# A change to a kernel

A Trainium2 kernel in raw Bass. Each change is traced through the code before it is run; then its result is given, and at the end why.

## The inputs

From the reference program:

~~~python
D_MODEL = 1024
BATCH = 1
SEQ = 512
DEPTH = 1
HEAD_DIM = 64
RET_HEADS = 8
DSA_HEADS = 8
RET_WIDTH = RET_HEADS * HEAD_DIM
DSA_WIDTH = DSA_HEADS * HEAD_DIM
MIX_WIDTH = RET_WIDTH + DSA_WIDTH
IDX_HEADS = 8
IDX_DIM = 64
TOPK_MAX = 256
RET_CHUNK = 128
Q_BLOCK = 128
D_FF = 2816
CONV_WIDTH = 3
ROPE_THETA = 10000.0
EPS = 1e-6
IN_SIZES = (RET_WIDTH, RET_WIDTH, RET_WIDTH, RET_WIDTH,
            DSA_WIDTH, HEAD_DIM, HEAD_DIM,
            IDX_HEADS * IDX_DIM, IDX_DIM, IDX_HEADS)
IN_WIDTH = 4 * RET_WIDTH + DSA_WIDTH + 2 * HEAD_DIM + IDX_HEADS * IDX_DIM + IDX_DIM + IDX_HEADS
DEPTH_2 = 2
N_A_LAYERS = DEPTH_2 // 2
N_B_LAYERS = DEPTH_2 - N_A_LAYERS
HGRN_EXPAND = 128
HGRN_HEADS = D_MODEL // HGRN_EXPAND
HGRN_DK = HGRN_EXPAND
HGRN_DV = D_MODEL // HGRN_HEADS
HGRN_D_KEY = HGRN_HEADS * HGRN_DK
HGRN_D_VAL = HGRN_HEADS * HGRN_DV
HGRN_CHUNK = 64
NSA_HEADS = 16
NSA_KV_HEADS = 4
NSA_GROUP = NSA_HEADS // NSA_KV_HEADS
N_BRANCH = 3
CMP_BLOCK = 32
def setup_inputs(seed=0):
    out = dict(first_inputs(seed))
    for name, value in second_inputs(seed + 1).items():
        if name != "x":
            out[name + "_2"] = value
    return out
def setup_inputs(seed=0):
    import zlib
    import numpy as np
    out = dict(_drawn_inputs(seed))
    spreads = {}
    factors = {'mix_norm_post': 3.308,
     'ffn_norm_pre': 3.174,
     'ffn_norm_post': 4.669,
     'conv_b': 6.691,
     'ada_b_2': 3.399,
     'norm_mix_2': 8.0,
     'norm_ffn_2': 8.0,
     'hgrn_out_norm_2': 8.0,
     'kv_ada_b_2': 8.0,
     'kv_norm_2': 27.059,
     'nsa_k_norm_2': 25.988,
     'cmp_pos_2': 30.129,
     'nsa_q_norm_2': 27.963}
    for name, (base, spread) in spreads.items():
        noise = np.random.default_rng([zlib.crc32(name.encode()), seed]).standard_normal(out[name].shape)
        drawn = base * np.exp(spread * noise) if base else spread * noise
        out[name] = __import__('jax').numpy.asarray(drawn.astype(out[name].dtype))
    for name, factor in factors.items():
        out[name] = (out[name] * factor).astype(out[name].dtype)
    return out
~~~

## The kernel

This version passes the check below. Parts that the changes do not touch are left out, as marked.

~~~python
from contextlib import ExitStack
import numpy as np
import concourse.bass as bass
from concourse import mybir
F32 = mybir.dt.float32
F32R = mybir.dt.float32r
I8 = mybir.dt.int8
ALU = mybir.AluOpType
ACT = mybir.ActivationFunctionType
AX = mybir.AxisListType.X
P = 128
S = 512
NT = S // P
# ... lines 14 to 21 left out
NEG = -1e30
# ... lines 23 to 27 left out
NSA_H, NSA_KV, GROUP = 16, 4, 4
NCMP = 31
# ... lines 30 to 32 left out
HALF = 512
# ... lines 34 to 37 left out
def shape_constants():
# ... lines 39 to 48 left out
    same = (p[:, None] < HD) == (p[None, :] < HD)
# ... lines 50 to 60 left out
    cmp_bias = np.where(end[None, None, :] <= t[:, :, None], 0.0, NEG)
# ... lines 62 to 64 left out
def build(nc, io, out):
    ctx = ExitStack()
    with ctx:
        def sb(name, shape, dt=F32):
            return ctx.enter_context(nc.sbuf_tensor(name, shape, dt))
        def sem(name):
            return ctx.enter_context(nc.semaphore(name))
        ps = ctx.enter_context(nc.psum_tensor("ps", [P, 8, HALF], F32))
# ... lines 73 to 101 left out
        stat = sb("stat", [P, 256])
        fac = sb("fac", [P, 96])
# ... lines 104 to 106 left out
        eps = sb("eps", [P, 1])
        c_act = sb("c_act", [P, KT])
        best = sb("best", [P, 3, 8])
        ident = small[:, 0:128]
        rope_t = small[:, 128:512].rearrange("p (k t d) -> p k t d", k=3, t=NT)
        strip = small[:, 512:1024]
        cmp_bias = small[:, 1024:1148].rearrange("p (t c) -> p t c", t=NT)
        row_valid = small[:, 1148:1152]
# ... lines 115 to 120 left out
            return got
        bank_full = [sem(f"bank_full{b}") for b in range(8)]
        bank_free = [sem(f"bank_free{b}") for b in range(8)]
        landed = [sem(f"landed{r}") for r in range(2 * RING)]
        names = """ident_in consts_in x_in0 x_in1 x_in2 x_in3 vec_rows_in rows_in out_norm_in cmp_pos_in row_in out_done c_act_done ones_done norm_rms xn_ready
            mod_ready rope_done rope_mul kk_roped ret_tab_in ret_carried ret_scaled decayed rel_used picked ret_square ret_rms mixed_ready p_ready
            pv_done y_rms y_sq act_step dve_step hid_gate hid_done sg_done f_abs f_done logf_done k_done
# ... lines 128 to 134 stand in the diff
            if bank is None:
                bank = turn[0]
                turn[0] = (bank + 1) % 8
            assert key not in bank_use, key
            bank_use[key] = (bank, bank_fills[bank], bank_frees[bank])
            bank_fills[bank] += counted
            bank_frees[bank] += 1
        FULL, FREE = bank_full, bank_free
        def open_bank(key):
            b, _, free = bank_use[key]
            if free > 0:
                nc.tensor.wait_ge(FREE[b], free)
            return ps[:, b]
        def filled(eng, key):
            b, fill, _ = bank_use[key]
            eng.wait_ge(FULL[b], fill + 1)
            return ps[:, b]
        def full(key):
            return FULL[bank_use[key][0]]
        def free(key):
            return FREE[bank_use[key][0]]
        def evacuated(eng, key):
            b, _, f = bank_use[key]
            eng.wait_ge(FREE[b], f + 1)
        def own_order(eng, own):
            count = [0]
            def step(ins):
                ins.then_inc(own, 1)
                count[0] += 1
            def after(but=0):
                if count[0] > but:
                    eng.wait_ge(own, count[0] - but)
# ... lines 167 to 181 left out
        def columns(w, c0, n, at=0, width=None):
# ... lines 183 to 214 left out
        def ada_unit(m, j):
            unit(("ada", m, j), columns(ADA_W[m], j * HALF, HALF), ("sem", "acc_done", ADA_N[(m, j)] + 1),
                 ("sem", "acc_half", ADA_N[(m, j)] + 1))
# ... lines 218 to 380 left out
        Q_CHUNKS = [(t, j) for j in range(2) for t in reversed(range(NT))]
# ... lines 382 to 385 left out
        for step in PREP:
            if step[0] == "q":
                plan_bank(("nT", step[1], 0))
                plan_bank(("nT", step[1], 1))
            else:
                plan_bank(step if len(step) > 1 else step[0])
        for kv in range(2):
# ... lines 393 to 399 stand in the diff
            if 1 <= i <= len(GROUPS):
                plan_bank(("cT", i - 1), 4 + i % 2)
            if i >= 2:
                plan_bank(("cO", i - 2), 6 + i % 2)
        NSA_GROUPS = [(t, kp, br) for t in reversed(range(NT)) for kp in range(2) for br in range(2)]
        plan_attention("nsa", 8 * len(NSA_GROUPS), lambda i: (NSA_GROUPS[i // 8][0] + 1) * P)
# ... lines 406 to 424 left out
        iw = fac[:, 64:96].rearrange("p (t h) -> p t h", t=NT)
# ... lines 426 to 440 left out
        def ada_held(m, j):
            for i, held in ada_down.items():
                if (m, j) in held:
                    return ftmp[:, (2, 3, 0, 1)[held.index((m, j))]]
# ... lines 445 to 468 left out
        qn_t = h_t
# ... lines 470 to 478 left out
        kc_t = small2[:, 0:256].rearrange("p (c q i) -> p c q i", c=2, q=2)
# ... lines 480 to 486 left out
        cp = n_raw[:, 512:1024].rearrange("p (j h c) -> p j h c", j=2, h=8)
        cpt = n_raw[:, 1024:1536].rearrange("p (j q n) -> p j q n", j=2, q=2)
        n_tmp = n_raw[:, 3072:4096].rearrange("p (j n) -> p j n", j=2)
        n_ot = n_raw[:, 4096:5120].rearrange("p (j n) -> p j n", j=2)
        gates = n_hkv[:, 3072:3264].rearrange("p (t g) -> p t g", t=NT)
# ... lines 492 to 494 left out
        vec_at, at = {}, 0
# ... lines 496 to 529 left out
        def nsa_unit(i):
            t, kp, br = NSA_GROUPS[i // 8]
            g, ko = (i % 8) // 2, i % 2
            n = (t + 1) * P
            r = rows_of(ko)
            return dict(q=qr_t[r, kp * 4 + g, t * P:(t + 1) * P], k=k_t[r, 2 * br + kp, 0:n], n=n,
                        bias=strip[:, 3 * P - t * P:],
                        v=lambda b: v_nsa[:, b, br, kp * P + ko * HD:kp * P + (ko + 1) * HD], slot=ko * 4 + g)
# ... lines 538 to 543 stand in the diff
            if i == 0:
                eng.wait_ge(s["hid_done"], k + 1)
            else:
                evacuated(eng, ("up", i, k // 2, 2 + k % 2))
        def tok_keys(name):
            return [(u, t, (name, u, t)) for u in range(2) for t in range(NT)]
        def down_keys(i):
# ... lines 551 to 610 left out
        def _(pool):
            g = nc.gpsimd
            g.memset(ones[:, :], 1.0).then_inc(s["ones_done"], 1)
            g.memset(av_tok[:, NT], 0.0).then_inc(s["zero_done"], 1)
            def load_row(src, i, n):
                pool.dma_start(row[:, i, :], src.partition_broadcast(P)).then_inc(s["row_in"], 16)
            def load_gate(m):
                pool.wait_ge(s["x_ready_v"], STAGE_DONE[m])
                pool.dma_start(row[:, m % 2, :], io["ada_b_2"][m, 2 * D:3 * D].partition_broadcast(P)).then_inc(s[f"gate_row_in{m % 2}"], 16)
            for i, (name, t) in enumerate([(name, t) for name in ROPED if name != "kk" for t in range(NT)]):
                n = NT * ROPED.index(name) + t
                if (name, t) == ("rk", 0):
                    for h in range(4, RH):
                        evacuated(pool, ("index", NT - 1, h))
# ... lines 625 to 629 left out
                g.tensor_tensor(o, rope_a[:, n % 2], rope_b[:, n % 2], ALU.add).then_inc(s["rope_done"], 1)
# ... lines 631 to 633 left out
            for h in range(RH):
                evacuated(pool, ("ret_s", h))
                w = ret_sT[h].rearrange("p (t n) -> p t n", t=NT)
                g.tensor_tensor(w, w, ret_causal.unsqueeze(1).broadcast_to([P, NT, P]), ALU.mult).then_inc(s["decayed"], 1)
# ... lines 638 to 643 left out
            for u in range(2):
                for t in range(NT):
                    evacuated(pool, ("hg", u, t))
                    w = sg_half[u][:, t].rearrange("p (h d) -> p h d", h=4)
                    g.tensor_tensor(w, w, out_norm[:, :].unsqueeze(1).broadcast_to([P, 4, P]), ALU.mult).then_inc(s["sg_done"], 1)
# ... lines 649 to 653 left out
            for j in range(3):
                gain = qk_norm[:, j, :].rearrange("p (q d) -> p q d", q=2)
                cos, sin, nsin = [rope_t[:, i] for i in range(3)]
                for q in range(2):
                    g.tensor_tensor(rope_g[:, j, :, 32 * q:32 * q + 32], cos, gain[:, q:q + 1].broadcast_to([P, NT, HD // 2]), ALU.mult)\
                        .then_inc(s["tables_done"], 1)
                g.tensor_tensor(rope_g[:, j, :, 64:96], nsin, gain[:, 1:2].broadcast_to([P, NT, HD // 2]), ALU.mult).then_inc(s["tables_done"], 1)
# ... lines 661 to 666 stand in the diff
            pool.wait_ge(s["keys_zero"], 1)
            for i in range(len(NSA_GROUPS)):
                t, kp, br = NSA_GROUPS[i]
                evacuated(pool, ("nsa", "B", i))
                if i >= 1:
                    pool.wait_ge(s["nsa_added"], i)
                w = nsa_tok[:, t, kp * 512:(kp + 1) * 512]
                g.tensor_tensor(w, w, n_tmp[:, i % 2], ALU.add).then_inc(s["nsa_added"], 1)
        @block.scalar
        def _(act):
# ... lines 677 to 685 left out
            def x_part_ready(stage, t, half):
                act.wait_ge(s["x_ready_v"], X_DONE[stage, t, half])
            def sqrt_table():
                step(a.activation(stat[:, 224:225], eps[:, :], ACT.Sqrt))
            def x_rms(i, t):
                if i:
                    x_part_ready(i - 1, t, 1)
                step(a.activation(XN[i][:, t], x_tok[:, t], ACT.Square, accum_out=stat[:, t:t + 1]))
                after()
                a.activation(stat[:, 4 + t:5 + t], stat[:, t:t + 1], ACT.Sqrt, scale=1.0 / D, bias=eps[:, :]).then_inc(s["norm_rms"], 1)
            def x_half_square(i, t, half):
# ... lines 697 to 699 left out
                step(a.activation(XN[i][:, t, f], x_tok[:, t, f], ACT.Square, accum_out=stat[:, at:at + 1]))
                after()
                if half == 0:
                    step(a.activation(stat[:, 12 + t:13 + t], stat[:, t:t + 1], ACT.Identity, scale=1.0 / D, bias=eps[:, :]))
                else:
                    a.activation(stat[:, 4 + t:5 + t], stat[:, at:at + 1], ACT.Sqrt, scale=1.0 / D, bias=stat[:, 12 + t:13 + t])\
                        .then_inc(s["norm_rms"], 1)
            def y_square(stage, t, half):
                p = filled(act, part_key(stage, half, t))
                at = (16, 28)[half] + t
                step(a.activation(junk[:, 0:HALF], p, ACT.Square, accum_out=stat[:, at:at + 1]))
# ... lines 711 to 714 left out
                else:
                    act.wait_ge(s["y_sq"], 2 * NT * stage + PARTS[stage].index((0, t)) + 1)
# ... lines 717 to 753 left out
            def norm_out(i):
                if i in MIXER_NORM:
# ... lines 756 to 758 left out
                    for kt in range(KT):
                        if kt >= 2:
                            act.wait_ge(s["x0_split"], KT * MIXER_NORM[i] + kt - 1)
# ... lines 762 to 780 left out
                for kt in range(KT):
                    if kt >= 2:
                        act.wait_ge(s["x4_split"], kt - 1)
                    p = filled(act, ("xT", i, kt))
                    a.activation(ada_acc[:, kt % 2], p, ACT.Identity, scale=kv_gain[:, kt:kt + 1], bias=kv_shift[:, kt:kt + 1])\
                        .then_inc(s["kv_staged"], 1)
# ... lines 787 to 797 left out
            def out_parts(n, name):
                for kind, i in OUT_STEPS:
                    if kind == "x":
                        p = filled(act, (name, "T", i))
                        a.activation(x_hi[:, i], p, ACT.Copy).then_inc(s["out_hi"], 1)
# ... lines 803 to 928 left out
            def index_relu(t):
                n = (t + 1) * P
                for h in range(RH):
# ... lines 932 to 935 left out
                    a.activation(rel[:, i % 2, 0:n], p[:, 0:n], ACT.Relu).then_inc(free(("index", t, h)), 1)
# ... lines 937 to 948 left out
            def ret_root(i):
# ... lines 950 to 954 left out
                if i == RH + 7:
                    act.wait_ge(s["ret_rms"], 1)
                    a.activation(stat[:, 64:96], stat[:, 32:64], ACT.Sqrt, scale=1.0 / HD, bias=eps[:, :]).then_inc(s["ret_square"], 1)
# ... lines 958 to 965 left out
            def h_result(key, k):
# ... lines 967 to 987 left out
                elif k == 7:
                    for j in range(4):
                        evacuated(act, ("hf", u, j))
                    a.activation(HK[:, 4 * u:4 * u + 4], HK[:, 4 * u:4 * u + 4], ACT.Exp).then_inc(s["k_done"], 1)
                    a.activation(HG[:, 4 * u:4 * u + 4], HG[:, 4 * u:4 * u + 4], ACT.Exp).then_inc(s["f_done"], 1)
# ... lines 993 to 1018 left out
            for i in range(HH + 3):
# ... lines 1020 to 1028 left out
                if i >= 3:
                    p = filled(act, ("mix2", "T", i - 3))
                    a.activation(x_hi[:, i - 3], p, ACT.Copy).then_inc(s["out_hi"], 1)
# ... lines 1032 to 1040 left out
            def n_result(key, k):
# ... lines 1042 to 1052 left out
                if u == 2:
                    ins = a.activation(gates_e[:, k], p[:, 256:304], ACT.Exp, scale=-1.0)
                ins.then_inc(free((name, u, k)), 1)
            def raw_root(done, heads):
                act.wait_ge(s["raw_done"], done)
                sums, roots = [stat[:, at:at + 96].rearrange("p (t h) -> p t h", t=NT)[:, :, heads] for at in (32, 128)]
                a.activation(roots, sums, ACT.Sqrt, scale=1.0 / HD, bias=eps[:, :]).then_inc(s["raw_rms"], 1)
# ... lines 1060 to 1075 left out
            for what in PREP:
                if what[0] == "cmp1":
                    p = filled(act, what)
                    a.activation(h1[:, what[1], what[2]], p[:, 0:4 * NCMP].rearrange("p (h i) -> p h i", h=4), ACT.Silu).then_inc(free(what), 1)
                if what[0] == "q":
                    i = what[1]
                    t, j = Q_CHUNKS[i]
                    for b, dst in enumerate((qn_t, qr_t)):
                        p = filled(act, ("nT", i, b))
                        a.activation(dst[:, 4 * j:4 * j + 4, t * P:(t + 1) * P], p.rearrange("p (k n) -> p k n", k=4), ACT.Copy)\
                            .then_inc(free(("nT", i, b)), 1)
                if what == ("q", 0):
                    raw_root(4 * NT, slice(8, 16))
                if what == ("q", 3):
# ... lines 1090 to 1098 stand in the diff
                if i >= 1:
                    if i >= 3:
# ... lines 1101 to 1107 stand in the diff
            post(4)
            norm(5)
            ffn(2)
            for t in range(NT):
                x_part_ready(5, t, 1)
                act.dma_start(out[0, t * P:(t + 1) * P, :], x_tok[:, t]).then_inc(s["out_done"], 16)
            act.wait_ge(s["out_done"], 16 * NT)
        @block.vector
        def _(dve):
# ... lines 1117 to 1119 left out
            def bcast(ap, shape):
                return ap.broadcast_to(shape)
            def x_normed(i, t):
                dve.wait_ge(s["norm_rms"], NT * i + t + 1)
                step(v.reciprocal(stat[:, 8 + t:9 + t], stat[:, 4 + t:5 + t]))
                after()
                v.tensor_scalar(XN[i][:, t], x_tok[:, t], stat[:, 8 + t:9 + t], None, ALU.mult).then_inc(s["xn_ready"], 1)
# ... lines 1127 to 1129 left out
            def norm(i):
# ... lines 1131 to 1136 left out
                if i in MIXER_NORM:
                    for kt in range(KT):
# ... lines 1139 to 1141 left out
                        v.tensor_copy(x_hi[:, kt], ada_acc[:, kt % 2]).then_inc(s["x0_hi"], 1)
                        dve.wait_ge(s["x0_hi"], KT * MIXER_NORM[i] + kt + 1)
                        v.tensor_tensor((x2_lo if i else x0_lo)[:, kt], ada_acc[:, kt % 2], x_hi[:, kt].bitcast(F32), ALU.subtract)\
                            .then_inc(s["x0_split"], 1)
                    return
                if i in FFN_NORM:
                    for kt in range(KT):
# ... lines 1149 to 1151 left out
                        v.tensor_tensor(x_lo[:, kt], ftmp[:, kt % 4], x_hi[:, kt].bitcast(F32), ALU.subtract)\
# ... lines 1153 to 1156 left out
                for kt in range(KT):
                    dve.wait_ge(s["kv_staged"], kt + 1)
                    v.tensor_copy(xkv_hi[:, kt], ada_acc[:, kt % 2]).then_inc(s["x4_hi"], 1)
                    dve.wait_ge(s["x4_hi"], kt + 1)
                    v.tensor_tensor(xkv_lo[:, kt], ada_acc[:, kt % 2], xkv_hi[:, kt].bitcast(F32), ALU.subtract).then_inc(s["x4_split"], 1)
            def split_q(kt):
                evacuated(dve, ("xT", 4, kt))
                v.tensor_copy(x_hi[:, kt], q_stage[:, kt]).then_inc(s["x4_hi"], 1)
                dve.wait_ge(s["x4_hi"], KT + kt + 1)
                v.tensor_tensor(xq_lo[:, kt], q_stage[:, kt], x_hi[:, kt].bitcast(F32), ALU.subtract).then_inc(s["x4_split"], 1)
            def y_weighted(stage, half, t):
# ... lines 1168 to 1170 left out
                dve.wait_ge(s["y_sq"], 2 * NT * stage + PARTS[stage].index((half, t)) + 1)
                dve.wait_ge(s["row_in"], 32)
                v.tensor_tensor(STAGE_Y[stage][:, t, f], p, row[:, stage, f], ALU.mult).then_inc(free(key), 1)
            def y_added(stage, t):
                dve.wait_ge(s["y_sq"], 2 * NT * stage + PARTS[stage].index((1, t)) + 1)
# ... lines 1176 to 1179 left out
                v.scalar_tensor_tensor(x_tok[:, t], STAGE_Y[stage][:, t], stat[:, 24 + t:25 + t], x_tok[:, t], ALU.mult, ALU.add)\
                    .then_inc(s["x_ready_v"], 1)
# ... lines 1182 to 1207 left out
            def gated_added(stage, half, t):
                evacuated(dve, part_key(stage, half, t))
                f = slice(half * HALF, (half + 1) * HALF)
                v.tensor_tensor(x_tok[:, t, f], x_tok[:, t, f], STAGE_Y[stage][:, t, f], ALU.add).then_inc(s["x_ready_v"], 1)
# ... lines 1212 to 1244 left out
            def out_low(n, name, i):
                dve.wait_ge(s["out_hi"], KT * n + i + 1)
                p = filled(dve, (name, "T", i))
                v.tensor_tensor(x_lo[:, i], p, x_hi[:, i].bitcast(F32), ALU.subtract).then_inc(free((name, "T", i)), 1)
# ... lines 1249 to 1254 left out
            def ada_term(m, j, k):
# ... lines 1256 to 1263 left out
                if k == 4:
                    dve.wait_ge(s["acc_half"], n + 1)
# ... lines 1266 to 1268 left out
                if k == 3:
                    ins.then_inc(s["acc_half"], 1)
# ... lines 1271 to 1274 left out
            def ada_out(m, j):
                p = filled(dve, ("ada", m, j))
                if j >= 4:
                    dve.wait_ge(s[f"gate_row_in{m % 2}"], 16 * (m // 2 + 1))
                    r = row[:, m % 2, (j - 4) * HALF:(j - 3) * HALF]
                    v.tensor_tensor(r, p, r, ALU.add).then_inc(free(("ada", m, j)), 1)
# ... lines 1281 to 1309 left out
            def low(key, src, to=w_lo, hi=w_hi):
# ... lines 1311 to 1316 left out
                v.tensor_tensor(to[:, n % depth, 0:width], src, hi[:, n % depth, 0:width].bitcast(F32), ALU.subtract).then_inc(s["lo_done"], 1)
# ... lines 1318 to 1320 left out
            def up_taps(i, u, tiles):
                for q in tiles:
# ... lines 1323 to 1331 left out
                    v.scalar_tensor_tensor(buf[:, 2:S], p[:, 0:S - 2], vec[:, CONV + n:CONV + 1 + n],
                                           buf[:, 2:S], ALU.mult, ALU.add).then_inc(free(("up", i, u, q)), 1)
# ... lines 1334 to 1381 left out
            def hid_low(i, k):
                dve.wait_ge(s["hid_hi"], FT * i + k + 1)
                hi, lo = hid_parts(k)
                v.tensor_tensor(lo, hid[:, k], hi.bitcast(F32), ALU.subtract).then_inc(s["x_split"], 1)
            def rope(src, t, a, b, heads, read=None, elsewhere=False):
# ... lines 1387 to 1390 left out
                if elsewhere:
                    v.tensor_tensor(av, sv, bcast(cos.unsqueeze(1).unsqueeze(1), [P, heads, 2, HD // 2]), ALU.mult).then_inc(s["rope_mul"], 1)
                    v.tensor_tensor(bv[:, :, 0], sv[:, :, 1], bcast(nsin.unsqueeze(1), [P, heads, HD // 2]), ALU.mult).then_inc(s["rope_mul"], 1)
                    v.tensor_tensor(bv[:, :, 1], sv[:, :, 0], bcast(sin.unsqueeze(1), [P, heads, HD // 2]), ALU.mult).then_inc(free(read), 1)
# ... lines 1395 to 1404 left out
            def raw_squares(t, h0, n):
# ... lines 1406 to 1409 left out
                v.tensor_reduce(stat[:, 32 + 24 * t + h0:32 + n + 24 * t + h0], sq, AX, ALU.add).then_inc(s["raw_done"], 1)
# ... lines 1411 to 1413 left out
            def attention(name, bias_ready, finish):
                unit_of, n_units, (L, PB, PT, _), base = ATT[name]
                def logits(i):
# ... lines 1417 to 1423 left out
                    v.tensor_tensor_reduce(L[:, i % 4, 0:u["n"]], p[:, 0:u["n"]], u["bias"], -SCALE, 3e38,
                                           ALU.add, ALU.min, neg_max[:, i % 8:i % 8 + 1]).then_inc(free((name, "S", i)), 1)
# ... lines 1426 to 1447 left out
            v.memset(eps[:, :], EPS).then_inc(s["e_done"], 1)
            norm(0)
            def roped(k, t):
# ... lines 1451 to 1456 left out
                if name == "kk":
# ... lines 1458 to 1463 left out
                    v.tensor_tensor(o[:, 0:256].rearrange("p (j q d) -> p j q d", j=2, q=2), bcast(av, [P, 2, 2, HD]),
                                    bcast(bv, [P, 2, 2, HD]), ALU.add).then_inc(s["kk_roped"], 1)
                else:
                    rope(p, t, a, b, 8, (name, t), elsewhere=True)
            def index_sum(t):
                n = (t + 1) * P
                w = isc[t - 1]
                for h in range(RH):
                    i = RH * (t - 1) + h
                    evacuated(dve, ("index", t, h))
                    if h:
                        dve.wait_ge(s["rel_used"], i)
                        v.scalar_tensor_tensor(w, rel[:, i % 2, 0:n], iw[:, t, h:h + 1], w, ALU.mult, ALU.add).then_inc(s["rel_used"], 1)
# ... lines 1477 to 1496 left out
            for k, q in P1_PIECES:
# ... lines 1498 to 1508 left out
                if (k, q) == (INDEX_UNIT, 0):
                    dve.wait_ge(s["ret_tab_in"], 16)
                    for t in range(NT):
                        p = filled(dve, ("rv", t))
                        v.tensor_tensor(rv_tok[:, t].rearrange("p (h d) -> p h d", h=RH), p.rearrange("p (h d) -> p h d", h=RH),
                                        bcast(ret_key.unsqueeze(2), [P, RH, HD]), ALU.mult).then_inc(free(("rv", t)), 1)
# ... lines 1515 to 1522 left out
            def ret_states():
                for t in range(NT - 1):
# ... lines 1525 to 1529 left out
                    else:
                        v.tensor_tensor(R, p, ret_R[:, t - 1], ALU.add).then_inc(free(("ret_kv", t)), 1)
# ... lines 1532 to 1549 left out
            def dsa_bias(i):
# ... lines 1551 to 1572 left out
                if 0 <= t < NT:
                    after()
                    w = mixed[:, t, 0:512].rearrange("p (h d) -> p h d", h=RH)
                    v.tensor_tensor(w, w, bcast(r[:, t].unsqueeze(2), [P, RH, HD]), ALU.mult).then_inc(s["ret_scaled"], 1)
            def dsa_finish(g, base):
# ... lines 1578 to 1581 left out
                v.tensor_tensor(mixed[:, g, 512:1024].rearrange("p (h d) -> p h d", h=RH), p.rearrange("p (h d) -> p h d", h=RH),
                                bcast(rden[:, g % 2].unsqueeze(2), [P, RH, HD]), ALU.mult).then_inc(free(("dsa", "B", g)), 1)
# ... lines 1584 to 1590 left out
            def h_log(u, j):
# ... lines 1592 to 1594 left out
                v.scalar_tensor_tensor(HG[:, h], p, 0.0, f_work[0][:, j * S:(j + 1) * S], ALU.min, ALU.subtract).then_inc(s["logf_done"], 1)
                dve.wait_ge(s["logf_done"], h + 1)
                v.tensor_tensor(HK[:, h], HG[:, h], p, ALU.subtract).then_inc(free(("hf", u, j)), 1)
# ... lines 1598 to 1601 left out
            def lev_group(lv, g):
# ... lines 1603 to 1611 left out
                if lv < 0:
                    v.tensor_tensor(HQ[:, pair], HQ[:, pair], HG[:, pair], ALU.mult).then_inc(s["q_scaled"], 1)
                    v.tensor_tensor(diag[:, pair].rearrange("p h (s n) -> p (h s) n", s=NT), p.rearrange("p h (s n) -> p (h s) n", s=NT),
                                    bcast(ident.unsqueeze(1), [P, 2 * NT, P]), ALU.mult).then_inc(free(("lev", lv, g)), 1)
# ... lines 1616 to 1623 left out
                v.tensor_tensor(k, k, bcast(e[:, :, 1:2], [P, n, c]), ALU.mult).then_inc(s["k_scaled"], 1)
                v.tensor_tensor(q, q, bcast(e[:, :, 0:1], [P, n, c]), ALU.mult).then_inc(s["q_scaled"], 1)
# ... lines 1626 to 1647 left out
            for i in range(HH + 3):
# ... lines 1649 to 1653 left out
                if 1 <= i <= HH:
# ... lines 1655 to 1663 left out
                    v.tensor_tensor(w, w, bcast(r.unsqueeze(2), [P, NT, P]), ALU.mult).then_inc(free(("ho", h)), 1)
# ... lines 1665 to 1714 left out
            def k_chunk(t):
# ... lines 1716 to 1724 left out
                v.tensor_tensor(ko[:, t], b, ko[:, t], ALU.add).then_inc(s["rope2_done"], 1)
# ... lines 1726 to 1734 left out
            def q_chunk(i, next_norm=True):
# ... lines 1736 to 1743 left out
                v.tensor_tensor(n_o[:, i % 2], n_b[:, i % 2], n_o[:, i % 2], ALU.add).then_inc(s["rope2_done"], 1)
# ... lines 1745 to 1764 left out
            step(v.reciprocal(gates[:, :, :], gates_e[:, :, :]))
            def cmp_sums():
                p = filled(dve, "cmp2")
                step(v.tensor_copy(kc_raw, p[0:NCMP, 0:256]))
                v.memset(kc_t[:, :, :, :], 0.0).then_inc(s["cmp_zero"], 1)
                dve.wait_ge(s["cmp_zero"], 2)
                for gg in range(GROUP):
                    ins = v.tensor_copy(vc_diag[32 * gg:32 * gg + NCMP, :, gg], p[0:NCMP, 256:512].rearrange("p (h d) -> p h d", h=4))
                    if gg < GROUP - 1:
# ... lines 1774 to 1778 left out
                v.tensor_reduce(stat[0:NCMP, 244:248], kc_tok, AX, ALU.add).then_inc(s["cmp_sq"], 1)
            def cmp_keys():
                dve.wait_ge(s["cmp_rms"], 1)
                step(v.reciprocal(stat[0:NCMP, 252:256], stat[0:NCMP, 248:252]))
                after()
                step(v.tensor_tensor(kc_tok, kc_raw.rearrange("p (h d) -> p h d", h=4),
                                           bcast(stat[0:NCMP, 252:256].unsqueeze(2), [NCMP, 4, HD]), ALU.mult))
                after()
                dve.wait_ge(s["cmp_pos_in"], 64)
                v.tensor_tensor(kc_tok, kc_tok, bcast(cmp_norm[0:NCMP, :].unsqueeze(1), [NCMP, 4, HD]), ALU.mult).then_inc(s["cmp_tok"], 1)
            def cmp_turned():
                p = filled(dve, "cmpT")
                w = p[:, 0:64].rearrange("p (c i) -> p c i", c=2)[:, :, 0:NCMP]
                step(v.tensor_copy(kc_t[0:64, :, 0, 0:NCMP], w[0:64]))
                after()
                v.tensor_copy(kc_t[64:128, :, 1, 0:NCMP], w[64:128]).then_inc(free("cmpT"), 1)
            q_norm(2)
            for i in range(2, len(Q_CHUNKS)):
# ... lines 1797 to 1801 left out
                if i == 4:
                    cmp_keys()
                if i == 6:
                    cmp_turned()
            for i in range(len(GROUPS) + 2):
                if i < len(GROUPS):
                    t, kp = GROUPS[i]
# ... lines 1809 to 1834 stand in the diff
                                    p.rearrange("p (h d) -> p h d", h=8), bcast(f.unsqueeze(2), [P, 8, HD]), ALU.mult)\
                        .then_inc(free(("cO", i - 2)), 1)
            evacuated(dve, ("cO", len(GROUPS) - 1))
            evacuated(dve, ("cO", len(GROUPS) - 2))
            def nsa_finish(g, base):
                t, kp, br = NSA_GROUPS[g]
                dve.wait_ge(s["p_ready"], base + 8 * (g + 1))
                step(v.reciprocal(rden[:, g % 2], den[:, g % 2]))
                after()
                step(v.tensor_tensor(rden[:, g % 2], rden[:, g % 2], gates[:, t, 16 + 16 * br + 8 * kp:24 + 16 * br + 8 * kp], ALU.mult))
# ... lines 1845 to 1848 left out
                v.tensor_tensor(n_tmp[:, g % 2].rearrange("p (q g d) -> p g q d", q=2, g=4), p.rearrange("p (g q d) -> p g q d", g=4, q=2),
                                bcast(rden[:, g % 2].rearrange("p (q g) -> p g q", q=2).unsqueeze(3), [P, 4, 2, HD]),
# ... lines 1851 to 1858 left out
        def _(pe):
            mm = nc.tensor.matmul
            tr = nc.tensor.transpose
            def keep_busy(b, n, t=0):
                for _ in range(n):
                    tr(b[:, t * P:(t + 1) * P], ident, ident)
            pe.wait_ge(s["ident_in"], 16)
            def vec_turn():
                pe.wait_ge(s["vec_rows_in"], 16 * len(VEC_ROWS))
                b = open_bank("vec")
                tr(b[:, 0:64], vec_rows, ident[0:64, 0:64]).then_inc(full("vec"), 1)
            def other_rows():
                pe.wait_ge(s["rows_in"], ROWS_IN)
                b = open_bank("vec2")
                tr(b[:, 64:152], conv_rows[0], ident[0:88, 0:88])
                tr(b[:, 152:240], conv_rows[1], ident[0:88, 0:88])
                tr(b[:, 240:272], pos_rows[:, 0:128], ident[0:32, 0:32])
                tr(b[:, 272:304], pos_rows[:, 128:256], ident[0:32, 0:32])
                tr(b[:, 304:416], bias_rows, ident[0:112, 0:112]).then_inc(full("vec2"), 1)
# ... lines 1878 to 1923 left out
            def ada_row(m, j):
# ... lines 1925 to 1929 left out
                else:
                    mm(b, ones[:, :], ada_held(m, j), start=True, stop=True).then_inc(full(("ada", m, j)), 1)
# ... lines 1932 to 2062 left out
            def index_scores(t, i):
# ... lines 2064 to 2070 left out
                for h, b in zip((i - 1, i), banks):
                    r = rows_of(h % 2)
                    mm(b[:, 0:(t + 1) * P], T1["iq"][r, h // 2, t * P:(t + 1) * P], T1["kk"][r, 1, 0:(t + 1) * P],
                       start=True, stop=True).then_inc(full(("index", t, h)), 1)
            for k, q in P1_PIECES:
# ... lines 2076 to 2078 left out
                if k == 0:
                    pe.wait_ge(s["x0_split"], 2 * q + 2)
# ... lines 2081 to 2168 left out
            for key, k in H_PIECES:
# ... lines 2170 to 2172 left out
                pe.wait_ge(s["x0_split"], KT + k + 1)
# ... lines 2174 to 2198 left out
            for i in range(HH + 3):
                if i < HH:
# ... lines 2201 to 2206 left out
                    mm(b[:, P:2 * P], K[:, 2], Q[:, 3], start=True, stop=True).then_inc(full(("far", h, 0)), 1)
# ... lines 2208 to 2211 left out
                    mm(b[:, 3 * P:4 * P], K[:, 1], q8[:, h], start=True, stop=True).then_inc(full(("far", h, 1)), 1)
# ... lines 2213 to 2239 left out
            for key, k in N_PIECES:
# ... lines 2241 to 2243 left out
                pe.wait_ge(s["x4_split"], (KT if name == "nq" else 0) + k + 1)
# ... lines 2245 to 2266 left out
            for t in range(NT):
                pe.wait_ge(s["rope2_done"], t + 1)
                b = open_bank(("kT", t))
                for c in range(4):
                    ins = tr(b[:, c * P:(c + 1) * P], ko[:, t, c * P:(c + 1) * P], ident)
                ins.then_inc(full(("kT", t)), 1)
            def cmp_first(kv, n):
                w = arrived(pe, ("cmp1", kv)).rearrange("p (r n) -> p r n", r=16)
                b = open_bank(("cmp1", kv, n))
                for r in range(16):
                    ins = mm(b[:, 0:4 * NCMP], w[:, r, n * P:(n + 1) * P], win[:, kv, r].rearrange("p h i -> p (h i)"),
                             start=(r == 0), stop=(r == 15))
                ins.then_inc(full(("cmp1", kv, n)), 1)
            def cmp_second():
# ... lines 2281 to 2285 left out
                for kv in range(2):
                    for kh in range(NSA_KV):
                        for n in range(2):
                            ins = mm(b[0:NCMP, kv * 256 + kh * HD:kv * 256 + (kh + 1) * HD], h1[:, kv, n, kh], w2_sb[:, kv, n, :],
                                     start=(n == 0), stop=(n == 1))
                ins.then_inc(full("cmp2"), 1)
            def cmp_turn():
                pe.wait_ge(s["cmp_tok"], 1)
                b = open_bank("cmpT")
                for c in range(2):
                    ins = tr(b[:, 32 * c:32 * c + NCMP], kc_tok[:, 2 * c:2 * c + 2, :].rearrange("p h d -> p (h d)"), ident[0:NCMP, 0:NCMP])
                ins.then_inc(full("cmpT"), 1)
            def q_turn(i):
                for n, src in enumerate((n_a, n_o)):
# ... lines 2300 to 2303 left out
                    b = open_bank(("nT", i, n))
                    for c in range(4):
                        ins = tr(b[:, c * P:(c + 1) * P], src[:, i % 2, c * P:(c + 1) * P], ident)
                    ins.then_inc(full(("nT", i, n)), 1)
            for what in PREP:
                if what[0] == "cmp1":
                    cmp_first(what[1], what[2])
                elif what[0] == "q":
                    q_turn(what[1])
                elif what[0] == "cmp2":
                    cmp_second()
                else:
# ... lines 2316 to 2332 stand in the diff
                    pe.wait_ge(s["keys_zero"], 1)
                    b = open_bank(("cT", i - 1))
                    for q in range(2):
                        ins = tr(b[:, q * P:(q + 1) * P], cp[:, (i - 1) % 2, 4 * q:4 * q + 4, :].rearrange("p g c -> p (g c)"), ident)
# ... lines 2337 to 2343 stand in the diff
                                 start=True, stop=True)
                    ins.then_inc(full(("cO", i - 2)), 1)
            def turn_nsa():
                pe.wait_ge(s["nsa_added"], len(NSA_GROUPS) - 2)
                for kt in range(4):
                    turn(lambda t: nsa_tok[:, t, kt * P:(kt + 1) * P], ("mix3", "T", kt))
            attention("nsa", turn_nsa)
# ... lines 2351 to 2355 left out
nsa_k_norm_2 cmp_pos_2 cmp_w1_2 cmp_w2_2 nsa_w_q_2 nsa_q_norm_2 nsa_w_out_2 ffn_w_in_2 ffn_w_out_2""".split()
# ... lines 2357 to 2370 left out
~~~

## The check

Each version is built for the chip and then run in the instruction-level simulator with its race detector on. The run must end, and the outputs must be finite and agree with the reference within bounds. A version can fail by a data race, a semaphore race, a deadlock, NaN or inf, wrong values, a read of memory that it has not written, or a refusal by the build. The simulator fills memory that was never written with NaN and refuses most reads of bytes that still belong to an earlier tile. The race detector takes semaphore waits and drains, with what follows from them, as order. Queue order serves between TensorE's matmuls and transposes, except in the row-tile case below; on another engine it does not order a compute instruction's write after an earlier compute instruction's read, whatever the distance. It also counts as data races, when nothing orders them, two engines on one PSUM bank and 32-partition quadrant, reads included; two matmuls from different row tiles of one tiling mode into one bank and quadrant; and two Pool instructions in which different Q7 cores both read or both write the same 16 partitions, the cores being counted from each operand's start partition. A wait on an engine's compute instruction covers its earlier compute instructions. Most reads of SBUF or PSUM bytes last written under another tensor's name are refused, padding included.

## Change 1, to the kernel above

~~~diff
--- before.py
+++ after.py
@@ -128,7 +128,7 @@
             q_scaled k_scaled far_scaled ho_gated ho_rms cmp_sq cmp_rms cmp_tok cmp_l cmp_p raw_done
             raw_rms raw_norm rope2_done nsa_added u_done e_done conv_pre kvraw w2_in
             tables_done whole_done hi_done lo_done piece_done x_split hid_hi acc_done gate_row_in0 gate_row_in1
-            acc_half zero_done keys_zero k_shifted rk_shifted x0_hi x0_split kv_staged x4_hi x4_split out_hi cmp_zero x_ready_v""".split()
+            acc_half zero_done keys_zero k_shifted rk_shifted x0_hi x0_split kv_staged x4_hi x4_split out_hi cmp_zero cpt_ready cmp_den ones_in_place x_ready_v""".split()
         s = {n: sem(n) for n in names}
         bank_use, bank_fills, bank_frees, turn = {}, [0] * 8, [0] * 8, [0]
         def plan_bank(key, bank=None, counted=True):
@@ -393,7 +393,7 @@
             unit(("cmp1", kv), [[(lambda sl, h=h: sl[:, h * 2048:(h + 1) * 2048].rearrange("p (r n) -> p r n", r=8),
                                   w1[kv, h * 1024:(h + 1) * 1024, :].rearrange("(r p) n -> p r n", p=P))] for h in range(2)],
                  ("bank", ("cmp1", kv, 1)))
-        GROUPS = [(t, kp) for t in reversed(range(NT)) for kp in range(2)]
+        GROUPS = [(t, kp) for kp in range(2) for t in reversed(range(NT))]
         for i in range(len(GROUPS) + 2):
             if i < len(GROUPS):
                 plan_bank(("cS", i), i % 4)
@@ -538,6 +538,7 @@
         ATT = {"dsa": (dsa_unit, len(DSA_UNITS), (att_l, att_p, att_pt, att_ot), 0),
                "nsa": (nsa_unit, 8 * len(NSA_GROUPS), (n_l, n_p, n_pt, n_ot), len(DSA_UNITS))}
         neg_max = stat[:, 160:168]
+        cmp_ones = fac[:, 64:64 + GROUP]
         den = fac[:, 0:16].rearrange("p (j h) -> p j h", j=2)
         rden = fac[:, 16:32].rearrange("p (j h) -> p j h", j=2)
         def hid_ready(eng, i, k):
@@ -661,6 +662,11 @@
                 g.tensor_tensor(rope_g[:, j, :, 96:128], sin, gain[:, 0:1].broadcast_to([P, NT, HD // 2]), ALU.mult).then_inc(s["tables_done"], 1)
             g.tensor_tensor(cmp_norm[:, :], cmp_norm[:, :], qk_norm[:, 0, :], ALU.mult).then_inc(s["tables_done"], 1)
             filled(pool, ("nq", 2, NT - 1))
+            g.memset(cmp_ones, 0.0).then_inc(s["ones_in_place"], 1)
+            for gg in range(GROUP):
+                pool.wait_ge(s["ones_in_place"], gg + 1)
+                g.memset(cmp_ones[32 * gg:32 * gg + 32, gg:gg + 1], 1.0).then_inc(s["ones_in_place"], 1)
+            pool.wait_ge(s["ones_in_place"], GROUP + 1)
             g.memset(vc_diag[:, :, :, :], 0.0).then_inc(s["cmp_zero"], 1)
             pool.wait_ge(s["raw_norm"], 2 * len(Q_CHUNKS))
             g.memset(cp[:, :, :, NCMP:32], 0.0).then_inc(s["keys_zero"], 1)
@@ -1090,9 +1096,10 @@
                     act.wait_ge(s["cmp_sq"], 1)
                     a.activation(stat[0:NCMP, 248:252], stat[0:NCMP, 244:248], ACT.Sqrt, scale=1.0 / HD, bias=eps[0:NCMP, :])\
                         .then_inc(s["cmp_rms"], 1)
+                    step(a.activation(stat[:, 224:225], eps[:, :], ACT.Exp))
             for i in range(len(GROUPS) + 1):
                 if i < len(GROUPS):
-                    act.wait_ge(s["cmp_l"], i + 1)
+                    evacuated(act, ("cS", i))
                     if i >= 2:
                         filled(act, ("cT", i - 2))
                     a.activation(cp[:, i % 2, :, 0:NCMP], cl[:, i % 2], ACT.Exp, scale=SCALE).then_inc(s["cmp_p"], 1)
@@ -1101,7 +1108,7 @@
                         filled(act, ("cO", i - 3))
                     p = filled(act, ("cT", i - 1))
                     a.activation(cpt[:, (i - 1) % 2], p[:, 0:256].rearrange("p (q n) -> p q n", q=2), ACT.Copy)\
-                        .then_inc(free(("cT", i - 1)), 1)
+                        .then_inc(s["cpt_ready"], 1)
             attention("nsa", None)
             sqrt_table()
             out_parts(2, "mix3")
@@ -1809,26 +1816,20 @@
                     L = cl[:, i % 2]
                     if i >= 2:
                         dve.wait_ge(s["cmp_p"], i - 1)
-                    p = filled(dve, ("cS", i))
-                    v.tensor_tensor(L.rearrange("p (q g) c -> p g q c", q=2), p.rearrange("p (g q c) -> p g q c", g=4, q=2)[:, :, :, 0:NCMP],
-                                    bcast(cmp_bias[:, t].unsqueeze(1).unsqueeze(1), [P, 4, 2, NCMP]), ALU.add).then_inc(free(("cS", i)), 1)
-                    evacuated(dve, ("cS", i))
-                    step(v.tensor_reduce(fac[:, 32:40], L, AX, ALU.max))
+                    p = filled(dve, ("cS", i)).rearrange("p (g q c) -> p q g c", g=4, q=2)[:, :, :, 0:NCMP]
+                    top = fac[:, 32 + 8 * (i % 2):40 + 8 * (i % 2)].rearrange("p (q g) -> p q g", q=2)
+                    step(v.tensor_reduce(top, p, AX, ALU.max))
                     after()
-                    v.tensor_tensor(L, L, bcast(fac[:, 32:40].unsqueeze(2), [P, 8, NCMP]), ALU.subtract).then_inc(s["cmp_l"], 1)
-                if 1 <= i <= len(GROUPS):
-                    t, kp = GROUPS[i - 1]
-                    f = fac[:, 48 + 8 * ((i - 1) % 2):56 + 8 * ((i - 1) % 2)]
-                    dve.wait_ge(s["cmp_p"], i)
-                    step(v.tensor_reduce(fac[:, 40:48], cp[:, (i - 1) % 2, :, 0:NCMP], AX, ALU.add))
-                    after()
-                    step(v.reciprocal(fac[:, 40:48], fac[:, 40:48]))
-                    after()
-                    step(v.scalar_tensor_tensor(f, fac[:, 40:48], row_valid[:, t:t + 1], gates[:, t, 8 * kp:8 * kp + 8],
-                                                      ALU.mult, ALU.mult))
+                    v.tensor_tensor(L.rearrange("p (q g) c -> p q g c", q=2), p, bcast(top.unsqueeze(3), [P, 2, 4, NCMP]), ALU.subtract)\
+                        .then_inc(free(("cS", i)), 1)
                 if i >= 2:
                     t, kp = GROUPS[i - 2]
                     f = fac[:, 48 + 8 * (i % 2):56 + 8 * (i % 2)]
+                    dve.wait_ge(s["cmp_den"], i - 1)
+                    v.reciprocal(fac[:, 72:80], ps[:, bank_use["cT", i - 2][0], 0:8]).then_inc(free(("cT", i - 2)), 1)
+                    evacuated(dve, ("cT", i - 2))
+                    step(v.scalar_tensor_tensor(f, fac[:, 72:80], row_valid[:, t:t + 1], gates[:, t, 8 * kp:8 * kp + 8],
+                                                ALU.mult, ALU.mult))
                     p = filled(dve, ("cO", i - 2))
                     after()
                     v.tensor_tensor(nsa_tok[:, t, kp * 512:(kp + 1) * 512].rearrange("p (h d) -> p h d", h=8),
@@ -2316,17 +2317,17 @@
                     cmp_turn()
             for t in range(NT):
                 evacuated(pe, ("kT", t))
-            for i in range(len(Q_CHUNKS)):
-                for n in range(2):
-                    evacuated(pe, ("nT", i, n))
             evacuated(pe, "cmpT")
             for i in range(len(GROUPS) + 2):
                 if i < len(GROUPS):
                     t, kp = GROUPS[i]
+                    for n in range(2):
+                        evacuated(pe, ("nT", Q_CHUNKS.index((t, kp)), n))
                     b = open_bank(("cS", i))
+                    b = b.rearrange("p (h i) -> p h i", h=8)[:, :, 0:NCMP]
+                    mm(b, ident, cmp_bias[:, t].unsqueeze(1).broadcast_to([P, 8, NCMP]), start=True, stop=False)
                     for g in range(4):
-                        ins = mm(b[:, g * P:(g + 1) * P], qn_t[:, kp * 4 + g, t * P:(t + 1) * P],
-                                 kc_t[:, kp].rearrange("p q i -> p (q i)"), start=True, stop=True)
+                        ins = mm(b[:, 2 * g:2 * g + 2], qn_t[:, kp * 4 + g, t * P:(t + 1) * P], kc_t[:, kp, :, 0:NCMP], start=False, stop=(g == 3))
                     ins.then_inc(full(("cS", i)), 1)
                 if 1 <= i <= len(GROUPS):
                     pe.wait_ge(s["cmp_p"], i)
@@ -2337,7 +2338,12 @@
                     ins.then_inc(full(("cT", i - 1)), 1)
                 if i >= 2:
                     t, kp = GROUPS[i - 2]
-                    evacuated(pe, ("cT", i - 2))
+                    pe.wait_ge(s["cpt_ready"], i - 1)
+                    pe.wait_ge(s["ones_in_place"], GROUP + 1)
+                    b = ps[:, bank_use["cT", i - 2][0]]
+                    for q in range(2):
+                        ins = mm(b[:, 4 * q:4 * q + 4], cpt[:, i % 2, q, :], cmp_ones, start=True, stop=True)
+                    ins.then_inc(s["cmp_den"], 1)
                     b = open_bank(("cO", i - 2))
                     for q in range(2):
                         ins = mm(b[:, q * 256:(q + 1) * 256], cpt[:, i % 2, q, :], vc_diag[:, 2 * kp + q].rearrange("p g d -> p (g d)"),
~~~

### Trace

**1. The diff, hunk by hunk.**
- Names: three semaphores, `cpt_ready`, `cmp_den`, `ones_in_place`.
- `GROUPS` becomes kp-major; plan keys cS, cT, cO keep their banks i%4, 4+, 6+.
- `cmp_ones = fac[:, 64:68]`.
- Pool: five memsets of `cmp_ones`, each incrementing `ones_in_place`.
- Scalar: one Exp into `stat[:, 224:225]`; the wait on `cmp_l` becomes `evacuated(act, ("cS", i))`; the cT copy increments `cpt_ready` in place of the bank's free.
- Vector: max and subtract directly from the cS bank, `top` in `fac` 32:48; the denominator comes from the cT bank, reciprocal into `fac` 72:80.
- TensorE: per-group nT waits, bias matmul into cS, four accumulating matmuls, two ones-matmuls into the cT bank.

**2. Group order and the nT waits.** `GROUPS` now equals `Q_CHUNKS`: (3,0),(2,0),(1,0),(0,0),(3,1)...(0,1). Group i reads `qn_t[:, kp*4+g, t*P:...]`, and the copy for chunk i writes `dst[:, 4*j:4*j+4, t*P:(t+1)*P]` with j = kp. `Q_CHUNKS.index((t, kp))` is i, so both copies of the needed chunk are waited for. Could cS(0) hit a bank where a later nT is still unread? `open_bank` waits for every planned earlier free of that bank, and all nT keys are planned before cS. The same holds for banks 4 to 7. After group 7 all sixteen nT waits have been passed, so `qr_t` is covered for the later attention. Closed.

**3. cS layout.** `kc_t` has 256 columns over c=2, q=2, so i is 64. The new output is viewed as 8 by 64, cut to 31 columns; `b[:, 2*g:2*g+2]` is h = 2g+q. Vector reads `"p (g q c) -> p q g c"`, the same h. The moving operand `kc_t[:, kp, :, 0:NCMP]` is [128,2,31], matching the output. The bias operand is [128,8,31], 248 columns, under 512, in one bank.

**4. Accumulation bits.** The bias matmul has `start=True`: it clears the whole bank's bits, writes and sets the 248 columns. The four others have `start=False` and touch only columns among those 248, so each adds. `stop` does nothing on the chip according to the Trainium skill's PSUM page, and the last one sets it anyway. All five outputs start at partition 0 and contract over 128 rows, so no row-tile pair arises.

**5. Values with the bias on the array.** Is 0 times -1e30 harmful? It gives a zero, finite. `ident.T @ cmp_bias[:, t]` returns the row's own bias. A fully masked row holds -1e30 everywhere, the max is the same value, the difference is 0 and exp is 1; `row_valid` then multiplies as before. Other masked entries give exp of a huge negative, 0. The bias is added before `scale=SCALE`, as in the removed add.

**6. Arrival of the operands.** `cmp_bias` lies in `small`, outside `ident`. TensorE's visible wait is `ident_in`; the wait for `consts_in` is in lines left out. TensorE waits `rope2_done`, which Vector gives after rotary work from the `rope_t` tables, so constants arriving with those tables are ordered; no printed line contradicts this. `kc_t` is ordered by `evacuated(pe, "cmpT")`, the increment being on its last write.

**7. Vector, first half.** Trip i=0: `tensor_reduce` over [P,2,4,31] into `fac` 32:40, `step`, `after()`, then subtract with one PSUM input and one SBUF input. Only one tensor comes from PSUM, as the PSUM page requires. Trip 1 uses 40:48. Trip 2 rewrites 32:40: is the read by trip 0's subtract ordered? `dve.wait_ge(s["cmp_p"], 1)` needs the Exp of group 0, which waited for `evacuated(act, ("cS", 0))`, the increment on that subtract. The same chain orders `cl`. The last logits trip, i=7, waits `cmp_p` 6. The Exp reads `cl` after the subtract's own completion, so dropping `cmp_l` loses nothing.

**8. ones.** Who used `fac` 64:96 before? In the printed lines `iw`, read by Vector in `index_sum`. Pool first passes `filled(pool, ("nq", 2, NT - 1))`; those matmuls waited `x4_split` from much later Vector work, so the reads are finished. The memset of zero goes to 1; gg=0 waits 1, gg=3 waits 4, and the fifth reaches 5. For gg = 1, 2 and 3 the partial memset maps cores from its start partition, for example core 0 onto partition 32 for gg = 1, so it conflicts with the full memset unless ordered; `pool.wait_ge(s["ones_in_place"], gg + 1)` orders it. TensorE waits 5. The tensor name is `fac` throughout, and `fac` 72:80 is disjoint from 64:68.

**9. Denominator.** The transpose puts (g c) on partitions, 32g+c. `cmp_ones[32g:32g+32, g]` is 1, so column 4q+g sums head (q,g). The 32nd entry is zero from Pool's memset of `cp[:, :, :, NCMP:32]`, awaited through `keys_zero`. The order (q g) agrees with `gates[:, t, 8*kp:8*kp+8]`. Every sum is at least 1 because of the max, so the reciprocal is finite.

**10. The cT bank.** Group 0: transposes fill bank 5 in trip 1; the Scalar copy increments `cpt_ready` to 1; TensorE in trip 2 waits 1 and overwrites columns 0:8. No Scalar read overlaps. The second `start=True` clears bits but not columns 0:4. `cmp_den` reaches 1; Vector in trip 2 waits 1, reads, and increments the bank's free once. Trip 3 opens bank 5 for group 2 after that free. Group 7: TensorE waits `cpt_ready` 8 in trip 9, Vector waits `cmp_den` 8. One fill and one free per key still match `plan_bank`.

**11. cpt and f reuse.** `cpt` slot 0 is rewritten for group 2 at Scalar trip 3 after `filled(act, ("cO", 0))`, which follows both readers on TensorE. For `f`, trip 4 rewrites slot 0 last read by trip 2's multiply: `evacuated(dve, ("cT", 2))` waits on the reciprocal of trip 4, later than that multiply on Vector, and a wait covers earlier instructions. That wait also makes `fac` 72:80 visible. Its rewriting by trip i+1 follows trip i's `after()`, placed before the multiply.

**12. Cycle?** TensorE trip i needs `cmp_p` i, from Vector's subtract of group i-1, then free of cT(i-3), which Vector gives in trip i-1 after `cmp_den` i-2 from TensorE trip i-1. Vector's logits for trip i-1 precede that and need only cS(i-1), issued earlier. Scalar's `filled(act, ("cO", i - 3))` is produced in TensorE trip i-1, which needs cpt copy i-3 from Scalar trip i-2. All arrows point to earlier work.

**13. The extra Exp.** It writes `stat` column 224, outside `roots` (128:224), and reads `eps`. The earlier dummy Sqrt write is ordered by `cmp_sq`, whose chain passes Scalar's own `h1` work; nothing printed reads column 224.

**14. Semaphore names.** Three more are added; the total cannot be formed from the printed lines, but bank semaphores take 16 and the names a modest number.

**15. Weighing.** The riskiest new access is the ones-matmul into a cT bank Scalar has just read; `pe.wait_ge(s["cpt_ready"], i - 1)` closes it. What remains are unseen placements (`cl`, the `consts_in` wait). The forecast is a pass.

Verdict before the run: it passes the check (chance of passing: 83 in 100).

### Result

The version passed the check. It also gave the right result on a Trainium2 chip.

## Why change 1 passed

A near version failed with a data race:

~~~text
RaceCondition: Serialization hazard (Pool instruction with Q7 core 2 writing SBUF partitions 32-47 then Pool instruction with Q7 core 0 writing SBUF partitions 32-47): the earlier instruction is Pool instruction #63 and engine Pool is only synchronized with Pool instructions through #62 when the current instruction issues; two Q7 cores both reading, or both writing, the same 16 SBUF partitions at the same time can corrupt data and hang the Pool engine (seen on trn2 hardware). Make the Pool engine wait for the earlier instruction's completion before it issues the current one.
Earlier instruction:
[cut]
~~~

From that version to this one (the hunks that bear on the fault; 3 others are left out):

~~~diff
--- before.py
+++ after.py
@@ -663,8 +663,10 @@
             g.tensor_tensor(cmp_norm[:, :], cmp_norm[:, :], qk_norm[:, 0, :], ALU.mult).then_inc(s["tables_done"], 1)
             filled(pool, ("nq", 2, NT - 1))
+            g.memset(cmp_ones, 0.0).then_inc(s["ones_in_place"], 1)
+            for gg in range(GROUP):
+                pool.wait_ge(s["ones_in_place"], gg + 1)
+                g.memset(cmp_ones[32 * gg:32 * gg + 32, gg:gg + 1], 1.0).then_inc(s["ones_in_place"], 1)
+            pool.wait_ge(s["ones_in_place"], GROUP + 1)
             g.memset(vc_diag[:, :, :, :], 0.0).then_inc(s["cmp_zero"], 1)
-            for gg in range(GROUP):
-                for c in range(GROUP):
-                    g.memset(cmp_ones[32 * gg:32 * gg + 32, c:c + 1], 1.0 if c == gg else 0.0).then_inc(s["ones_in_place"], 1)
             pool.wait_ge(s["raw_norm"], 2 * len(Q_CHUNKS))
             g.memset(cp[:, :, :, NCMP:32], 0.0).then_inc(s["keys_zero"], 1)
~~~

The most fragile place is Pool's set-up of `cmp_ones`. Q7 cores are counted from an operand's start partition. In a memset starting at partition 0, core 2 writes partitions 32-47. In `cmp_ones[32 * gg:32 * gg + 32, gg:gg + 1]` with gg = 1, core 0 writes them. The message states the rule: Pool must wait for the earlier instruction's completion before issuing the later one. The GPSIMD page likewise says that consecutive Pool instructions are no barrier between cores.

The near version issued `g.memset(vc_diag[:, :, :, :], 0.0)` and then sixteen partial memsets with no wait between them. The named cores fit `vc_diag` followed by a `cmp_ones` memset at start 32. This pair is likely rather than certain, since the text of both instructions is cut off.

Here the zero memset raises `ones_in_place` to 1, and `pool.wait_ge(s["ones_in_place"], gg + 1)` makes gg = 0 wait for that. The four partial memsets cover different partitions from one another. They raise the count from 1 to 5. `pool.wait_ge(s["ones_in_place"], GROUP + 1)` then holds the whole-height `vc_diag` memset until they finish. Both sides of the partial memsets are thus ordered. The version without that last wait was not run.

The trace in hindsight. Step 8 decided it, but only halfway: it orders the partial memsets after the zero memset and does not test them against the `vc_diag` memset that follows, which `pool.wait_ge(s["ones_in_place"], GROUP + 1)` protects. Step 15 ranks the cT bank as riskiest and leaves this pair out.

Step 12 is false in "need only cS(i-1)": logits in Vector trip i-1 also wait `cmp_p` for i-2 once that trip is 2 or more. That is earlier Scalar work, so there is still no cycle.

Step 6 on `consts_in`, step 13 on the old Sqrt write and the semaphore total of step 14 rested on left-out lines. The pass settles these for the check, as it does the unseen placement of `cl`.

To carry over. When Pool memsets that start at partitions 32, 64 or 96 are added, check the Pool instructions both before and after them for other Q7 cores writing the same 16 partitions, and find the completion wait on each side.
